# A change to a kernel

A Trainium2 kernel in raw Bass. Each change is traced through the code before it is run; then its result is given, and at the end why.

## The inputs

From the reference program:

~~~python
D_MODEL = 1024
BATCH = 1
SEQ = 256
DEPTH = 1
GRID_W = 64
D_MIX = D_MODEL
D_CONV = D_MIX // 2
D_ATTN = D_MIX - D_CONV
HEAD_DIM = 64
N_HEADS = D_ATTN // HEAD_DIM
CONV_WIDTH = 31
NA_ROWS = 8
NA_COLS = 16
D_FF = -(-8 * D_MODEL // (3 * 256)) * 256
D_IN = 2 * D_CONV + 3 * D_ATTN
EPS = 1e-6
DEPTH_2 = 2
CHUNK = 64
ATTN_WIDTH = D_MODEL // 2
ATTN_HEADS = ATTN_WIDTH // HEAD_DIM
ROPE_DIM = HEAD_DIM // 4
ROPE_THETA = 500000.0
IDX_HEADS = 4
IDX_DIM = 64
IDX_SCALE = (IDX_DIM ** -0.5) * (IDX_HEADS ** -0.5)
TOPK_MAX = 256
QBLOCK = 64
CONV_WIDTH_2 = D_MODEL // 2
CONV_GROUPS = 8
CONV_K = 3
N_BRANCH = 2
MLP_HIDDEN = 4 * D_MODEL
PROJ_SIZES = (ATTN_WIDTH, ATTN_WIDTH, ATTN_WIDTH, IDX_HEADS * IDX_DIM, IDX_DIM, IDX_HEADS,
              CONV_WIDTH_2, CONV_WIDTH_2, CONV_WIDTH_2, N_BRANCH * D_MODEL)
IN_COLS = sum(PROJ_SIZES)
_drawn_inputs = setup_inputs
def setup_inputs(seed=0):
    out = dict(first_inputs(seed))
    for name, value in second_inputs(seed + 1).items():
        if name != "x":
            out[name + "_2"] = value
    return out
def setup_inputs(seed=0):
    import zlib
    import numpy as np
    out = dict(_drawn_inputs(seed))
    spreads = {}
    factors = {'q_norm_g': 5.871,
     'k_norm_g': 7.095,
     'conv_ln_g': 2.86,
     'conv_ln_b': 3.057,
     'norm_final_2': 23.686,
     'rpb': 7.03,
     'norm2_g': 4.217,
     'norm_mix_2': 3.178,
     'norm_mlp_2': 9.408}
    for name, (base, spread) in spreads.items():
        noise = np.random.default_rng([zlib.crc32(name.encode()), seed]).standard_normal(out[name].shape)
        drawn = base * np.exp(spread * noise) if base else spread * noise
        out[name] = __import__('jax').numpy.asarray(drawn.astype(out[name].dtype))
    for name, factor in factors.items():
        out[name] = (out[name] * factor).astype(out[name].dtype)
    return out
~~~

## The kernel

This version passes the check below. Parts that the changes do not touch are left out, as marked.

~~~python
from contextlib import ExitStack, contextmanager
import numpy as np
import concourse.bass as bass
from concourse import mybir
F32 = mybir.dt.float32
F32R = mybir.dt.float32r
ALU = mybir.AluOpType
ACT = mybir.ActivationFunctionType
AX_X = mybir.AxisListType.X
P = 128
D = 1024
T = 256
NT = T // P
KD = D // P
HEADS, DH = 8, 64
DA = HEADS * DH
KA = DA // P
GRID_W, NA_ROWS, NA_COLS = 64, 8, 16
GRID_ROWS = T // GRID_W
TAPS = 31
RPB_COLS = 2 * NA_COLS - 1
# ... lines 22 to 28 left out
IDX_HEADS = 4
# ... lines 30 to 33 left out
SCALE = DH ** -0.5
IDX_SCALE = (64 ** -0.5) * (IDX_HEADS ** -0.5)
# ... lines 36 to 38 left out
COLS = 256
# ... lines 40 to 44 left out
L_CONV, L_ATTN, L_MIX, L_MLP = 22, 26, 30, 34
# ... lines 46 to 49 left out
L_TOKEN_COLS = [IQ0, 0, DA, 2 * DA]
L_COLS = [CC0, CC0 + 256, CH0, CH0 + 256, CB0, CB0 + 256] + [G0 + COLS * i for i in range(8)]
A_COLS = [512, 0, 768, 256]
A_TOKEN_COLS = [1024, 1536, 2048]
# ... lines 54 to 58 left out
L_FIRST = 8
A_TOKENS, A_FEATURES = 3, 4
L_TOKENS = L_FIRST // 2
L_FEAT = L_CONV - L_FIRST
POOL_LINKS = 23
SHIFTS = 4
SHIFT_CH = P // SHIFTS
# ... lines 66 to 100 left out
def build(nc, d):
# ... lines 102 to 108 left out
    skewed = bass.AP(tensor=d["skew"].tensor, offset=0,
                     ap=[[GRID_W * SKEW_RUN, HEADS], [SKEW_RUN, GRID_W], [1, SKEW_RUN]])
    half_cu = T + 2 * PAD + 1
    rows_cu = 2 * half_cu
    scratch = [bass.AP(tensor=d["skew"].tensor, offset=at, ap=[[rows_cu, P], [half_cu, 2], [1, half_cu]])
               for at in (HEADS * GRID_W * SKEW_RUN, 0)]
    w_in2, w_attn2, w_conv2 = per_layer("w_in_2"), per_layer("w_attn_out_2"), per_layer("w_conv_out_2")
    w_mix2, w_mup2, w_mdown2 = per_layer("w_mix_out_2"), per_layer("w_mlp_up_2"), per_layer("w_mlp_down_2")
    with ExitStack() as ctx:
# ... lines 118 to 134 left out
        kT = sb("kT", [P, KA, T])
        prob = sb("prob", [P, 2, NT * T])
# ... lines 137 to 140 left out
        ident = sb("ident", [P, P])
# ... lines 142 to 148 left out
        iw = sb("iw", [P, NT, IDX_HEADS])
# ... lines 150 to 163 left out
        wmask = sb("wmask", [P, GRID_ROWS, GRID_W], mybir.dt.bfloat16)
        ident16 = sb("ident16", [P, P], mybir.dt.bfloat16)
        rtmp = sb("rtmp", [P, 4, NT * HEADS * ROPE_HALF])
        itmp = sb("itmp", [P, 4, NT * IDX_HEADS * ROPE_HALF])
        uhi, ulo = uhl[:, :, 0:T], uhl[:, :, T:2 * T]
        xnt = xn[:].rearrange("p (t a) b -> p t (a b)", t=NT)
        expo = [xn[:, b, :].rearrange("p (t k) -> p t k", t=NT) for b in range(4)]
        iqtok = y[:, 0:2, :]
        iktok = y[:, 2, :].rearrange("p (t c) -> p t c", t=NT)
        iqT = prob[:, 0, :].rearrange("p (c t) -> p c t", c=2)
        ikT = prob[:, 1, 0:T]
# ... lines 175 to 178 left out
        gfin = qT[:].rearrange("p a b -> p (a b)")
        ff_e = [xn[:, 0, :], xn[:, 1, :]]
        ff_h = [xn[:, 2, :], xn[:, 3, :]]
        diag = rtmp[:, 0:2, :]
        spread = big[:].rearrange("p a b -> p (a b)")[:, HEADS * BIAS_ROW:HEADS * BIAS_ROW + HALF_GROUPS * SHIFTED]
        shifted = spread.rearrange("p (r x) -> p r x", r=HALF_GROUPS)
        mask32 = itmp[:, 0, 0:SHIFT_CH]
        crow = qtok[0:DVE_SETS * SHIFTS * KA, 0, 0:P]
        rq = itmp[:, 2, 0:16]
        kcol = itmp[:, 1, 0:DVE_SETS * SHIFTS * KA]
        kst = [v.rearrange("p a b -> p (a b)").rearrange("p (g r m) -> p g r m", g=TAP_SETS, r=2)
               for v in (cB[:, 0:2, :], cB[:, 2:4, :], wk[:], rtmp[:])]
        mlp_h = [xn[:, 0, :], xn[:, 1, :], xn[:, 2, :]]
        bias_run = big[:].rearrange("p a b -> p (a b)")[:, 0:HEADS * BIAS_ROW].rearrange("p (h x) -> p h x", h=HEADS)
# ... lines 193 to 199 stand in the diff
        w_lo = sem("w_lo")
        used = sem("used")
        x_in = [sem(f"x_in{h}") for h in range(2)]
        a_low = sem("a_low")
        a_sum = sem("a_sum")
        half_in = sem("half_in")
        half_hi = sem("half_hi")
        half_lo = sem("half_lo")
        par_in = sem("par_in")
        rope_in = sem("rope_in")
        skew_in = sem("skew_in")
        shift_out = sem("shift_out")
        bias_in = sem("bias_in")
        gfin_in = sem("gfin_in")
# ... lines 214 to 240 left out
        s_ps = sem("s_ps")
# ... lines 242 to 244 left out
        p_ps = sem("p_ps")
        p_T = sem("p_T")
# ... lines 247 to 299 left out
        def unit_size(layer, j):
            if layer and j < 2:
                return KD // 2 * IDXW
            return KA * COLS if layer and L_CONV <= j < L_MIX else UNIT
# ... lines 304 to 307 left out
        def rotate(eng, link, v, nh, tmp):
            x1, x2 = v[:, :, :, 0:ROPE_HALF], v[:, :, :, ROPE_HALF:2 * ROPE_HALF]
            cos = rope[:, :, 0:ROPE_HALF].unsqueeze(2).broadcast_to([P, NT, nh, ROPE_HALF])
            sin = rope[:, :, ROPE_HALF:2 * ROPE_HALF].unsqueeze(2).broadcast_to([P, NT, nh, ROPE_HALF])
# ... lines 312 to 323 left out
        def quarter_bank(i, c, layer):
            pair = ((acc[0], col[2]), (acc[2], col[3]), (acc[1], col[0] if layer else acc[0]),
                    (acc[3], col[1] if layer else acc[2]))[i]
            return pair[c // 2][:, c % 2 * P:c % 2 * P + P]
        def first_bank(f):
            return (acc + [col[2], col[3]] + acc)[f][:, 0:T]
        def chunk_count(k, i, c):
            return 16 * k + 4 * i + c + 1
        def feature_count(k, f):
            return chunk_count(k, 1 + 2 * (f // 4), f % 4)
        def bias(t, h):
            first = bias_run[:, h, (GRID_ROWS - 2 - 2 * t) * RPB_COLS:(GRID_ROWS - 2 - 2 * t) * RPB_COLS + 1]
            return bass.AP(tensor=first.tensor, offset=first.offset, ap=[first.ap[0], [RPB_COLS, GRID_ROWS], [1, GRID_W]])
        def mid(buf, s):
            return buf[:, 2 * s:2 * s + 2, :]
        def first_block(a):
            return isinstance(a, int) and a == 0
# ... lines 341 to 348 stand in the diff
        @block.sync
        def _(sp):
            def load(u, src, size=UNIT, free=...):
                free = u if free is ... else free
                if free is not None and not (isinstance(u.turns, int) and u.st < RING):
                    sp.wait_ge(w_lo, free.upto(RING))
                dst = raw[:, u.slot, 0:size].rearrange("p (k n) -> p k n", n=src.shape[-1])
                sp.dma_start(dst, src).then_inc(landed[u.slot], 16)
            for h in range(2):
                cs = slice(h * 512, h * 512 + 512)
                sp.dma_start(x[:, :, cs], d["x"][0].rearrange("(t p) n -> p t n", p=P)[:, :, cs]).then_inc(x_in[h], 16)
            first = w_in[:, :, A_COLS[0]:A_COLS[0] + COLS]
            into = raw[:, 0, :].rearrange("p (k n) -> p k n", n=COLS)
            sp.dma_start(into[:, 0:KD // 2, :], first[:, 0:KD // 2, :]).then_inc(half_in, 16)
            sp.dma_start(into[:, KD // 2:KD, :], first[:, KD // 2:KD, :]).then_inc(landed[0], 16)
# ... lines 364 to 381 left out
            for j in range(1, A_OUT):
                if j < len(A_COLS):
                    load(a_unit(j), w_in[:, :, A_COLS[j]:A_COLS[j] + COLS])
                else:
                    h, at = j % 2, A_TOKEN_COLS[j // 2 - 2]
                    load(a_unit(j), w_in[:, 4 * h:4 * h + 4, at:at + DA])
# ... lines 388 to 394 left out
                if j == 8:
                    shift_store(0)
                    rh, rw = d["rpb"].shape[2:]
                    runs = bass.AP(tensor=d["rpb"].tensor, offset=(NA_ROWS - GRID_ROWS) * rw + NA_COLS - 1,
                                   ap=[[rh * rw, HEADS], [-1, GRID_W], [1, SKEW_RUN]])
                    sp.dma_start(skewed, runs).then_inc(skew_in, 16)
                if j == 9:
                    shift(0)
                    sp.wait_ge(skew_in, 16)
                    for half in range(2):
                        at = (1 - half) * RPB_COLS
                        sp.dma_start(bias_run[half * GRID_W:half * GRID_W + GRID_W, :, 0:BIAS_RUN],
                                     skewed[:, :, at:at + BIAS_RUN].rearrange("h q x -> q h x")).then_inc(bias_in, 16)
# ... lines 408 to 416 left out
            with sp.Fori(0, LOOPS) as i:
                for q in range(2):
                    at = i * (2 * COLS) + (1 + q) * COLS
                    load(a_unit(A_FF + 2 + 3 * q, i), w_gate[:, :, bass.ds(at, COLS)])
                    load(a_unit(A_FF + 3 + 3 * q, i), w_up[:, :, bass.ds(at, COLS)])
                    load(a_unit(A_FF + 4 + 3 * q, i), w_down[:, bass.ds(i * 4 + 2 * q, 2), :])
            load(a_unit(A_UNITS - 1), w_down[:, 2 * FF_BLOCKS - 2:2 * FF_BLOCKS, :])
            with sp.Fori(0, LAYERS) as l:
                def of(w):
                    return w[:, bass.ds(l, 1)].rearrange("p l k n -> p (l k) n")
                for j in range(L_CONV):
                    h, at = j % 2, (L_TOKEN_COLS[j // 2] if j < L_FIRST else L_COLS[j - L_FIRST])
                    if j < L_FIRST:
                        n = IDXW if j < 2 else DA
                        load(l_unit(l, j), of(w_in2)[:, 4 * h:4 * h + 4, at:at + n], KD // 2 * n,
                             None if j == 2 else l_unit(l, 2 if j == 1 else j))
                    else:
                        load(l_unit(l, j), of(w_in2)[:, :, at:at + COLS])
                for at, w in ((L_CONV, w_conv2), (L_ATTN, w_attn2)):
                    for i in range(4):
                        load(l_unit(l, at + i), of(w)[:, :, COLS * i:COLS * i + COLS], KA * COLS)
# ... lines 438 to 454 left out
        def _(pe):
# ... lines 456 to 459 left out
            def token_half(u, h, banks, n=DA, k=None, between=None):
# ... lines 461 to 472 left out
                for t in range(NT):
                    for f in range(4):
                        mm = pe.matmul(banks[t][:, 0:n], uhi[:, 4 * h + f, t * P:t * P + P], wl[:, f, :],
                                       start=False, stop=h == 1 and f == 3)
                mm.then_inc(used, 1)
            def col_features(u, bank, hi_in, lo_in, kc=KD, between=None):
                for c in range(COLS // P):
                    for k in range(kc):
                        cs = slice(c * P, c * P + P)
                        mm = mm3(bank[:, c * T:c * T + T], whi_v(u)[:, k, cs], wlo_v(u)[:, k, cs],
# ... lines 483 to 485 left out
                mm.then_inc(used, 1)
            def wide_high(u, n, c, f):
                pe.matmul(col[2 * n + c][:], whi_v(u)[:, f, c * P:c * P + P], uhl[:, f, :], start=f == 0, stop=False)
            def wide_low(u, n):
                pe.wait_ge(w_lo, u.upto())
                for c in range(COLS // P):
                    for f in range(KD):
                        mm = pe.matmul(col[2 * n + c][:, 0:T], wlo_v(u)[:, f, c * P:c * P + P], uhl[:, f, 0:T],
                                       start=False, stop=f == KD - 1)
                mm.then_inc(used, 1)
# ... lines 496 to 514 left out
            def first_features(u):
                for h in range(2):
# ... lines 517 to 523 left out
                    for c in range(COLS // P):
                        for f in range(4 * h, 4 * h + 4):
                            mm = pe.matmul(col[c][:, 0:T], wlo_v(u)[:, f, c * P:c * P + P], uhl[:, f, 0:T],
                                           start=False, stop=f == KD - 1)
                mm.then_inc(used, 1)
            def rows_half(u, t, hi_in, lo_in, start, stop, between=None):
                for h in range(2):
                    if h == 1 and between:
                        between()
                    for c in range(2):
                        tok = slice(t * P, t * P + P)
                        cs = slice(h * 512, h * 512 + 512)
                        mm = mm3(acc[2 * t + h][:], hi_in[:, c, tok], lo_in[:, c, tok],
                                 whi_v(u, D)[:, c, cs], wlo_v(u, D)[:, c, cs], start and c == 0, stop and c == 1)
                return mm
# ... lines 539 to 541 left out
            def turn_quarter(k, i, layer=False):
                t, h = QUARTERS[i]
                pe.wait_ge(x_new, quarter_count(k, i))
                for c in range(4):
# ... lines 546 to 548 left out
                    tr = pe.transpose(quarter_bank(i, c, layer), x[:, t, f * P:f * P + P], ident[:])
                    if c % 2:
                        tr.then_inc(u_ps, 1)
            def last_rows(parts, k=None, ready=None, layer=False):
                for i, (t, h) in enumerate(FINAL if k is None else QUARTERS):
                    tok, cs = slice(t * P, t * P + P), slice(h * 512, h * 512 + 512)
                    for n, (u, hi_in, lo_in) in enumerate(parts):
                        if i == 0 and ready:
                            ready(n)
                        for c in range(2):
                            mm = mm3(acc[2 * t + h][:], hi_in[:, c, tok], lo_in[:, c, tok],
                                     whi_v(u, D)[:, c, cs], wlo_v(u, D)[:, c, cs], False, n == len(parts) - 1 and c == 1)
                        if i == 3:
                            mm.then_inc(used, 1)
                    if i < 3:
                        mm.then_inc(acc_ok, 1)
# ... lines 565 to 568 left out
            def spread_rn(bank, count):
                pe.wait_ge(diag_ok, count)
                for t in range(NT):
                    mm = pe.matmul(bank[:, t * P:t * P + P], ones[:], diag[:, t, :], start=True, stop=True)
                mm.then_inc(rb_ps, 1)
            def keep_warm(n, bank=col[0]):
                for _ in range(n):
                    pe.matmul(bank[:], zeros[:, 0:P], zeros[:], start=True, stop=True)
            def parameter_transposes():
                pe.wait_ge(par_in, 16)
                pe.transpose(col[0][:, 0:G_N], grow[0:G_N, :], ident[0:G_N, 0:G_N]).then_inc(par_ps, 1)
            def tap_transposes():
                pe.wait_ge(taps_in, 16 * (SHIFTS + 2))
                pe.transpose(acc[2][:, 0:TAP_SETS * GROUPS], krow[:], ident[:])
                n = DVE_SETS * SHIFTS * KA
                pe.transpose(acc[2][:, P:P + n], crow, ident[0:n, 0:n]).then_inc(kx_ps, 1)
            def turn(tok, n):
                for b in range(2):
                    bank = acc[2 * n + b]
                    for c in range(2):
                        for t in range(NT):
                            f = 2 * b + c
                            tr = pe.transpose(bank[:, c * T + t * P:c * T + t * P + P], tok[:, t, f * P:f * P + P], ident[:])
                    tr.then_inc(qk_ps, 1)
            def score_pair(a, p):
# ... lines 594 to 625 stand in the diff
                if p >= 1:
                    pe.wait_ge(o_lo, HEADS // 2 * a + p)
                for kt in range(NT):
                    t0 = 0 if kt * P < keys(a, 0) else P
                    for e in range(2):
                        off, h = DH * e, 2 * p + e
                        mm = pe.matmul(O_BANK[off:off + DH, t0:T], vtok[:, kt, h * DH:h * DH + DH],
                                       prob[:, e, kt * T + t0:kt * T + T], start=kt == 0, stop=kt == NT - 1)
                        if kt == NT - 1:
                            mm.then_inc(o_ps, 1)
            pe.wait_ge(consts, 4)
            keep_warm(WARM_START)
            parameter_transposes()
            for f in range(KD):
# ... lines 640 to 643 left out
                for t in range(NT):
                    tr = pe.transpose(first_bank(f)[:, t * P:t * P + P], x[:, t, f * P:f * P + P], ident[:])
                tr.then_inc(u_ps, 1)
            def first_scores():
                pe.wait_ge(wmask_ok, 5)
                score_pair(0, 0)
            def convolve(c):
                first = DVE_SETS if c < 2 else 0
                for g in range(first, TAP_SETS):
                    for q in range(SHIFTS):
                        mm = pe.matmul(CONV_BANK[c][SHIFT_CH * q:SHIFT_CH * q + SHIFT_CH, 0:T], kst[2 * (c % 2) + q // 2][:, g, q % 2, :],
                                       shifted[:, SHIFTS * (c % 2) + q, SHIFTS * g:SHIFTS * g + T], start=g == first, stop=g == TAP_SETS - 1)
                mm.then_inc(conv_ps, 1)
            for j in range(A_OUT):
# ... lines 658 to 670 left out
                elif j < 4:
                    wide_features(u, j % 2)
                else:
                    n = j // 2 % 2
                    token_half(u, j % 2, col[2 * n:2 * n + 2], between=first_scores if j == A_OUT - 1 else None)
                if j == 0:
                    tap_transposes()
                if j == 1:
                    spread_rn(acc[3], 1)
# ... lines 680 to 693 left out
            for p in range(HEADS // 2):
                if p + 1 < HEADS // 2:
                    score_pair(0, p + 1)
# ... lines 697 to 700 left out
                else:
                    value_pair(0, p - 1)
                if p < 2:
                    convolve(2 + p)
                    turn_probs(0, 2 * p)
                elif p == 2:
                    pe.wait_ge(conv_sb, KA)
                    pe.wait_ge(conv_dve, DVE_TAPS)
                    for c in range(KA):
                        mm = pe.matmul(MU[:, 0:T], ones[:], y[:, c, :], start=c == 0, stop=c == KA - 1)
                    mm.then_inc(ln_mu, 1)
                    turn_probs(0, 2 * p)
                turn_probs(0, 2 * p + 1)
                if p == 2:
                    pe.wait_ge(w_lo, a_unit(A_OUT).upto())
                    pe.wait_ge(o_lo, 2)
                    pe.wait_ge(s_max, HEADS)
                    first_rows(0, lambda: turn_probs(0, HEADS - 2))
            pe.wait_ge(ln_sq, 2)
            for c in range(KA):
                mm = pe.matmul(VAR[:, 0:T], ones[:], lnsq[:, c, :], start=c == 0, stop=c == KA - 1)
            mm.then_inc(ln_var, 1)
            value_pair(0, HEADS // 2 - 1)
            first_rows(1, lambda: pe.wait_ge(o_lo, HEADS // 2)).then_inc(used, 1)
# ... lines 725 to 734 left out
            spread_rn(acc[3], 2)
# ... lines 736 to 754 left out
            for l in range(LAYERS):
                k = 2 + 2 * l
                for j in range(L_CONV):
# ... lines 758 to 762 left out
                    if j < 2:
                        token_half(u, j, col[2:4], IDXW, k, None if j else lambda: turn_quarter(k, 3, True))
                    elif j < L_FIRST:
                        n = (j // 2 + 1) % 2
                        token_half(u, j % 2, col[2 * n:2 * n + 2])
                    else:
                        wide_features(u, (j + 1) % 2)
                    if j == 2:
                        spread_rn(acc[3], 3 + l)
                    if j == 3:
                        pe.wait_ge(idx_tok, 2 * l + 2)
                        for c in range(2):
                            for t in range(NT):
                                pe.transpose(acc[0][:, c * T + t * P:c * T + t * P + P],
                                             iqtok[:, t, c * P:c * P + P], ident[:])
                        for t in range(NT):
                            tr = pe.transpose(acc[1][:, t * P:t * P + P], iktok[:, t, :], ident[:])
                        tr.then_inc(idx_ps, 1)
# ... lines 781 to 791 stand in the diff
                        pe.wait_ge(rope_tok, 2 * l + 1)
                        turn(qtok, 0)
                    if j == 7:
                        pe.wait_ge(rope_tok, 2 * l + 2)
# ... lines 796 to 808 stand in the diff
                    pe.wait_ge(fevac, A_FEATURES + L_FEAT * l + (L_FEAT - 1 if i < 2 else L_FEAT))
                    if i == 0:
                        pe.wait_ge(c_lo, 3 + l)
                    col_features(u, col[(i + 2) % 4], mhi[:, 0:KA, :], mlo[:, 0:KA, :], KA)
                    if i == 0:
                        value_pair(1 + l, HEADS // 2 - 1)
                for i in range(4):
                    u = l_unit(l, L_ATTN + i)
                    pe.wait_ge(w_lo, u.upto())
                    pe.wait_ge(merge_rd, 8 * l + i + 1)
                    if i == 0:
                        pe.wait_ge(o_lo, HEADS // 2 * (2 + l))
                    col_features(u, col[(i + 2) % 4], mhi[:, KA:KD, :], mlo[:, KA:KD, :], KA)
                for i in range(4):
                    u = l_unit(l, L_MIX + i)
# ... lines 824 to 848 left out
        def _(act):
            chain = Chain(act, act_chain)
            def split(u, size=UNIT):
# ... lines 852 to 854 left out
                act.activation(whi[:, u.buf, 0:size], raw[:, u.slot, 0:size], ACT.Copy).then_inc(w_hi, 1)
            def raw_hi(k, gain, at, middle=None, layer=False):
                for i, (t, h) in enumerate(QUARTERS):
                    if i == 2 and middle:
                        middle()
                    for c in range(4):
# ... lines 861 to 863 left out
                        act.activation(uhi[:, f, t * P:t * P + P], quarter_bank(i, c, layer), ACT.Copy,
                                       scale=gain[:, at + f:at + f + 1]).then_inc(u_hi, 1)
# ... lines 866 to 869 left out
                else:
                    act.wait_ge(x_new, quarter_count(k, 3))
                for t in range(NT):
                    junk = xnt[:, t, :] if isinstance(k, int) and k == 0 else big[:, 4 * t:4 * t + 4, :].rearrange("p a b -> p (a b)")
                    act.activation(junk, x[:, t, :], ACT.Square, accum_out=ss[:, t:t + 1]).then_inc(sq_done, 1)
            def deviations(k):
                act.wait_ge(sq_done, NT * k + NT)
                act.activation(sd[:, 0:NT], ss[:, 0:NT], ACT.Sqrt, bias=eps[:, 0:1], scale=1.0 / D).then_inc(sd_done, 1)
            def spread_rn(bank, count):
                act.wait_ge(rb_ps, count)
                act.activation(rnb[:], bank[:, 0:T], ACT.Copy).then_inc(rb_sb, 1)
            def exps(a, h):
                act.wait_ge(s_max, HEADS * a + h + 1)
                for t in range(NT):
# ... lines 884 to 897 stand in the diff
            def evacuate_tokens(u, n, dst):
                act.wait_ge(used, u.upto())
                for t in range(NT):
                    out = act.activation(dst[:, t, :], col[2 * (n % 2) + t][:], ACT.Copy, scale=rn[:, t:t + 1])
                out.then_inc(evac, 1)
            def copy_turned(a, n, dst, gain=1.0):
                for b in range(2):
                    act.wait_ge(qk_ps, 4 * a + 2 * n + b + 1)
                    act.activation(dst[:, 2 * b:2 * b + 2, :], acc[2 * n + b][:].rearrange("p (c t) -> p c t", c=2),
                                   ACT.Copy, scale=gain).then_inc(qk_T, 1)
            act.dma_start(grow[0:G_N, :], d["params"][0:G_N, :]).then_inc(par_in, 16)
            def parameters():
                act.wait_ge(par_ps, 1)
                act.activation(gcol[:], col[0][:, 0:G_N], ACT.Copy).then_inc(par_sb, 1)
                act.activation(qg[:], col[0][:, G_QG:G_QG + 1], ACT.Copy, scale=SCALE).then_inc(par_sb, 1)
                act.wait_ge(par_sb, 2)
            def split_half(h):
                cs = slice(h * UNIT // 2, h * UNIT // 2 + UNIT // 2)
                act.wait_ge((half_in, landed[0])[h], 16)
                act.activation(whi[:, 0, cs], raw[:, 0, cs], ACT.Copy).then_inc((half_hi, w_hi)[h], 1)
            def low_part(j):
# ... lines 919 to 921 left out
                act.activation(vtok[:, j % 2, :].rearrange("p (c t) -> p c t", c=2), wide[j % 2][:, :, T:2 * T], ACT.Copy)\
# ... lines 923 to 926 left out
            for f in range(KD):
                act.wait_ge(u_ps, f + 1)
                act.activation(uhi[:, f, :], first_bank(f), ACT.Copy, scale=gcol[:, G_N1 + f:G_N1 + f + 1]).then_inc(u_hi, 2)
# ... lines 930 to 936 left out
            for j in range(A_OUT):
# ... lines 938 to 944 left out
                if j:
                    if j == 9:
                        copy_turned(0, 1, kT, gcol[:, G_KG:G_KG + 1])
# ... lines 948 to 950 left out
                if j == 6 or j == 8:
                    act.wait_ge(qss, n + 1)
                    act.activation(sd[:], ss[:], ACT.Sqrt, bias=eps[:, 0:1], scale=1.0 / DH).then_inc(qsd, 1)
# ... lines 954 to 957 left out
                if j == 0:
                    act.wait_ge(kx_ps, 1)
                    act.activation(kx[:], acc[2][:, 0:TAP_SETS * GROUPS], ACT.Copy).then_inc(kx_sb, 1)
                    act.activation(kcol, acc[2][:, P:P + DVE_SETS * SHIFTS * KA], ACT.Copy).then_inc(kx_sb, 1)
                elif j in (1, 3):
                    if j == 1:
                        spread_rn(acc[3], 1)
                    act.wait_ge(fevac, j)
                    act.activation(vtok[:, 0, :], vtok[:, 0, :], ACT.Sigmoid).then_inc(sig, 1)
                elif j in (5, 7, 9):
# ... lines 968 to 974 left out
            for p in range(HEADS // 2):
                h = 2 * p
                if h + 2 < HEADS:
                    exps(0, h + 2)
                if p >= 2:
                    o_split(0, p - 1)
                copy_probs(0, h)
                if p == 1:
                    o_split(0, 0)
                if p < 2:
                    exps(0, h + 3)
                copy_probs(0, h + 1)
# ... lines 987 to 995 left out
            o_split(0, 3)
# ... lines 997 to 1002 left out
            for p in range(2):
                act.wait_ge(c_ok, p + 1)
                act.activation(mhi[:, 2 * p:2 * p + 2, :], y[:, 2 * p:2 * p + 2, :], ACT.Copy).then_inc(c_hi, 1)
# ... lines 1006 to 1012 left out
            def gate_low(q, gate):
                act.wait_ge(used, gate.upto())
                act.activation(ff_e[q].rearrange("p (c t) -> p c t", c=2), wide[0][:, :, T:2 * T], ACT.Copy).then_inc(ff_b, 1)
# ... lines 1016 to 1018 left out
            def up_low(q, up):
                act.wait_ge(used, up.upto())
                act.activation(ff_e[1 - q].rearrange("p (c t) -> p c t", c=2), wide[1][:, :, T:2 * T], ACT.Copy).then_inc(ff_c, 1)
            def ff_split(h, s, count):
                act.wait_ge(ff_ok, count)
                act.activation(mid(mhi, s), h.rearrange("p (c t) -> p c t", c=2), ACT.Copy).then_inc(ff_hi, 1)
# ... lines 1025 to 1037 left out
            spread_rn(acc[3], 2)
# ... lines 1039 to 1048 left out
            with act.Fori(0, LAYERS) as l:
# ... lines 1050 to 1057 left out
                for j in range(L_CONV):
                    u = l_unit(l, j)
                    if j >= 14:
                        exps(1 + l, j - 14)
                    if j:
                        split(l_unit(l, j + 2), unit_size(True, j + 2))
                    if j == 3:
                        spread_rn(acc[3], 3 + l)
                    if j == 4:
                        act.wait_ge(idx_ps, l + 1)
                        act.activation(iqT, acc[0][:].rearrange("p (c t) -> p c t", c=2), ACT.Copy).then_inc(idx_T, 1)
                        act.activation(ikT, acc[1][:, 0:T], ACT.Copy).then_inc(idx_T, 1)
                    if j == 5:
                        act.wait_ge(lgt_ps, l + 1)
                        for h in range(IDX_HEADS):
                            act.activation(big[:, 2 * h:2 * h + 2, :], acc[h][:].rearrange("p (t k) -> p t k", t=NT),
                                           ACT.Relu).then_inc(lgt_sb, 1)
                    if j == 7:
# ... lines 1076 to 1083 stand in the diff
                            act.activation(iqtok[:, t, :], col[2 + t][:, 0:256], ACT.Copy, scale=rn[:, t:t + 1])
                            act.activation(iktok[:, t, 0:64], col[2 + t][:, 256:320], ACT.Copy, scale=rn[:, t:t + 1])
                            out = act.activation(iw[:, t, :], col[2 + t][:, 320:IDXW], ACT.Copy, scale=rni[:, t:t + 1])
                        out.then_inc(evac, 1)
                    elif j in (3, 5, 7):
                        evacuate_tokens(u, j // 2 + 1, (qtok, ktok, vtok)[j // 2 - 1])
                    elif j >= L_FIRST:
                        act.wait_ge(used, u.upto())
                        if j in (8, 10):
                            act.wait_ge(qk_ps, 4 * (1 + l) + j - 6)
                        act.activation(feature_dst(j), wide[(j + 1) % 2][:, :, T:2 * T], ACT.Copy).then_inc(flow, 1)
# ... lines 1095 to 1103 stand in the diff
                        o_split(1 + l, 3)
                        act.wait_ge(fevac, A_FEATURES + L_FEAT * l + L_FEAT)
                    if j < L_MIX:
                        f = 2 * (j - L_CONV) + (KD if j < L_ATTN else -KD)
                        act.activation(big[:, f:f + 2, :], big[:, f:f + 2, :], ACT.Sigmoid).then_inc(gate_ok, 1)
                    if j > L_ATTN and j <= L_MIX:
                        i = j - L_ATTN - 1
                        act.wait_ge(merge_rd, 8 * l + 4 + i + 1)
                        act.activation(uhi[:, 2 * i:2 * i + 2, :], big[:, 2 * i:2 * i + 2, :], ACT.Copy).then_inc(g_hi, 1)
                raw_hi(3 + 2 * l, lg, LG_MLP)
                done = FF_BLOCKS + MLP_BLOCKS * l
                def low_half(s, n, up):
                    act.wait_ge(used, up.upto())
                    act.activation(mlp_h[s].rearrange("p (c t) -> p c t", c=2), wide[n][:, :, T:2 * T], ACT.Copy).then_inc(ff_act, 1)
                split(l_unit(l, L_MLP + 1))
# ... lines 1119 to 1137 left out
            for i, (t, h) in enumerate(FINAL):
# ... lines 1139 to 1141 left out
                if h == 1:
# ... lines 1143 to 1148 left out
                    act.activation(xnt[:, t, 0:512], xnt[:, t, 0:512], ACT.Copy, scale=rn[:, 2 + t:3 + t]).then_inc(fin_act, 1)
        @block.vector
        def _(dve):
# ... lines 1152 to 1157 left out
            def residual(k, i, unit, scaled, order=QUARTERS):
# ... lines 1159 to 1164 left out
                if scaled:
                    add = dve.scalar_tensor_tensor(xq, acc[2 * t + h][:], rn[:, t:t + 1], xq, ALU.mult, ALU.add)
                else:
                    add = dve.tensor_tensor(xq, acc[2 * t + h][:], xq, ALU.add)
                add.then_inc(x_new, 1)
            def raw_norm(k, gain, at, unit, scaled, middle=None, layer=False):
                def lo(i):
                    t, h = QUARTERS[i]
                    tok = slice(t * P, t * P + P)
                    for c in range(4):
# ... lines 1175 to 1177 left out
                        dve.scalar_tensor_tensor(ulo[:, f, tok], quarter_bank(i, c, layer),
                                                 gain[:, at + f:at + f + 1], uhi[:, f, tok].bitcast(F32),
# ... lines 1180 to 1193 left out
            def inverse(count):
                dve.wait_ge(sd_done, count)
                link(dve.reciprocal(rn[:, 0:NT], sd[:, 0:NT]))
                for t in range(NT):
                    out = dve.tensor_scalar(diag[:, t, :], ident[:], rn[:, t:t + 1], float(DA), ALU.mult, ALU.mult)
                out.then_inc(diag_ok, 1)
            def softmax_max(a, h):
                dve.wait_ge(s_ps, HEADS * a + h + 1)
                if h >= 4:
                    dve.wait_ge(p_ps, HEADS * a + h - 3)
                dve.memset(apart[:], 0.0)
                for t in range(NT):
                    n = keys(a, t)
                    add = bias(t, h) if first_block(a) else wk[:, t, 0:n]
                    ins = dve.tensor_tensor_reduce(expo[h % 4][:, t, 0:n], S_BANK[h % 2][:, t * T:t * T + n], add, 1.0,
# ... lines 1209 to 1212 left out
            def softmax_norm(a, h):
                dve.wait_ge(s_exp, NT * (HEADS * a + h + 1))
                link(dve.reciprocal(rden[:, h % 4, :], den[:, h % 4, :]))
                for t in range(NT):
                    p = expo[h % 4][:, t, 0:keys(a, t)]
# ... lines 1218 to 1222 left out
            def o_split(a, p):
                dve.wait_ge(o_hi, HEADS // 2 * a + p + 1)
                dve.tensor_tensor(mlo[:, KA + p, :], O_BANK[:, 0:T], mhi[:, KA + p, :].bitcast(F32), ALU.subtract)\
                    .then_inc(o_lo, 1)
# ... lines 1227 to 1252 left out
            def scale_gate_a(i):
                v = vtok[:, 0, :].rearrange("p (c t) -> p c t", c=2)
                dve.wait_ge(a_sum, 2 * i + 1)
                dve.tensor_tensor(v, v, rnb[:].unsqueeze(1).broadcast_to([P, 2, T]), ALU.mult).then_inc(fevac, 1)
            def gated(i):
# ... lines 1258 to 1261 left out
                dve.tensor_tensor(cu[:, 2 * i:2 * i + 2, PAD:PAD + T], vtok[:, 1, :].rearrange("p (c t) -> p c t", c=2),
                                  rnb[:].unsqueeze(1).broadcast_to([P, 2, T]), ALU.mult).then_inc(glu, 1)
                dve.wait_ge(glu, i + 1)
            def tap_stationaries(half):
                if half == 0:
                    dve.wait_ge(kx_sb, 1)
                    dve.wait_ge(consts, 4)
                    for s in range(SHIFTS):
                        at = slice(SHIFT_CH * s, SHIFT_CH * s + SHIFT_CH)
                        ins = dve.tensor_copy(mask32[at, :], ident[at, at])
                    link(ins)
                kxv = kx[:].rearrange("p (g r) -> p g r", r=GROUPS)
                for n, out in enumerate(kst):
# ... lines 1275 to 1277 left out
                    ins = dve.tensor_tensor(out[:, g:TAP_SETS, :, :], kxv[:, g:TAP_SETS, r:r + 2].unsqueeze(3).broadcast_to(shape),
                                            mask32.unsqueeze(1).unsqueeze(1).broadcast_to(shape), ALU.mult)
# ... lines 1280 to 1291 left out
            def norm_probs(h):
                dve.wait_ge(s_exp, NT * (h + 1))
                link(dve.reciprocal(rden[:, h % 4, :], den[:, h % 4, :]))
                for t in range(NT):
                    ins = dve.tensor_scalar(expo[h % 4][:, t, :], expo[h % 4][:, t, :], rden[:, h % 4, t:t + 1], None, ALU.mult)
# ... lines 1297 to 1312 left out
            for j in range(A_OUT):
# ... lines 1314 to 1328 left out
                if j in (6, 8):
                    n = (j - 6) // 2
                    tok = (qtok, ktok)[n][:].rearrange("p t (h d) -> p (t h) d", d=DH)
                    dve.wait_ge(qsq, n + 1)
                    dve.tensor_reduce(ss[:], xn[:, 0:2, :].rearrange("p t (h d) -> p (t h) d", d=DH), AX_X, ALU.add)\
# ... lines 1334 to 1336 left out
                    dve.tensor_tensor(tok, tok, rq.unsqueeze(2).broadcast_to([P, NT * HEADS, DH]), ALU.mult)\
# ... lines 1338 to 1355 left out
            for p in range(HEADS // 2):
                for e in range(2):
                    h = 2 * p + e
                    norm_probs(h)
                    if h + 2 < HEADS:
# ... lines 1361 to 1365 left out
                if p >= 1:
                    o_split(0, p - 1)
                if p < 2:
                    conv_evac(2 + p)
                for c in range(2 if p == 2 else 0):
# ... lines 1371 to 1373 left out
                    dve.tensor_tensor(y[:, f, :], y[:, f, :], MU[:, 0:T].unsqueeze(1).broadcast_to([P, 2, T]), ALU.subtract)\
# ... lines 1375 to 1377 left out
            o_split(0, 3)
# ... lines 1379 to 1404 left out
            def gate_scale(q, count):
                e = ff_e[q].rearrange("p (c t) -> p c t", c=2)
                dve.wait_ge(ff_a, count)
                dve.tensor_tensor(e, e, rnb[:].unsqueeze(1).broadcast_to([P, 2, T]), ALU.mult).then_inc(ff_g, 1)
# ... lines 1409 to 1456 left out
            with chain.loop(LAYERS, LAYER_LINKS) as l:
                n0 = A_TOKENS + L_TOKENS * l
                def feature_evac(j):
# ... lines 1460 to 1464 left out
                    dve.tensor_tensor(dst, dst, rnb[:].unsqueeze(1).broadcast_to([P, 2, T]), ALU.mult).then_inc(fevac, 1)
# ... lines 1466 to 1471 left out
                for j in range(L_CONV):
# ... lines 1473 to 1480 left out
                    if j == 1:
                        dve.wait_ge(evac, n0 + 1)
                        rotate(dve, link, iqtok.rearrange("p t (h d) -> p t h d", d=64), IDX_HEADS, itmp).then_inc(idx_tok, 1)
# ... lines 1484 to 1487 left out
                    if j == 5:
                        for h in range(IDX_HEADS):
                            dve.wait_ge(lgt_sb, IDX_HEADS * l + h + 1)
                            for t in range(NT):
                                n = P * (t + 1)
                                out, lgt, wt = wk[:, t, 0:n], big[:, 2 * h + t, 0:n], iw[:, t, h:h + 1]
                                if h == 0:
                                    link(dve.tensor_scalar(out, lgt, wt, None, ALU.mult))
                                else:
                                    link(dve.scalar_tensor_tensor(out, lgt, wt, out, ALU.mult, ALU.add))
                        dve.memset(wk[0:CHUNK, 0, CHUNK:P], NOT_ADMISSIBLE)
                        dve.memset(wk[:, 0, P:T], 0.0)
                        link(dve.memset(wk[0:CHUNK, 1, P + CHUNK:T], NOT_ADMISSIBLE))
                    if 6 <= j < 10:
                        select(0, 2)
                        select(1, 1)
                    if 10 <= j < 12:
                        select(1, 2)
# ... lines 1506 to 1518 stand in the diff
                    if j == L_CONV:
                        o_split(1 + l, 3)
                    if L_ATTN < j <= L_MIX:
                        i = j - L_ATTN - 1
                        f = slice(2 * i, 2 * i + 2)
                        dve.wait_ge(g_hi, 4 * l + i + 1)
                        dve.tensor_tensor(ulo[:, f, :], big[:, f, :], uhi[:, f, :].bitcast(F32), ALU.subtract)\
                            .then_inc(g_lo, 1)
                    if j < L_ATTN:
                        i = j - L_CONV
                        g = big[:, KD + 2 * i:KD + 2 * i + 2, :]
                        dve.wait_ge(gate_ok, 8 * l + i + 1)
                        dve.wait_ge(used, l_unit(l, j).upto())
                        dve.tensor_tensor(g, col[(i + 2) % 4][:].rearrange("p (c t) -> p c t", c=2), g, ALU.mult).then_inc(merge_rd, 1)
                    elif j < L_MIX:
# ... lines 1534 to 1537 left out
                        link(dve.tensor_tensor(m, col[(i + 2) % 4][:].rearrange("p (c t) -> p c t", c=2), m, ALU.mult))
# ... lines 1539 to 1589 left out
        def _(pool):
# ... lines 1591 to 1593 left out
            link(pool.memset(ident[:], 0.0))
            pool.affine_select(out=ident[:], in_=ident[:], compare_op=ALU.not_equal, fill=1.0, base=0,
                               pattern=[[-1, P]], channel_multiplier=1).then_inc(consts, 1)
            link(pool.memset(wmask[:], 0.0))
            n, half = GRID_W - NA_COLS, NA_COLS // 2
            for i, p0 in enumerate((0, GRID_W)):
                v = wmask[p0:p0 + GRID_W, :, :]
# ... lines 1601 to 1608 left out
            pool.tensor_copy(ident16[:], ident[:]).then_inc(wmask_ok, 1)
            pool.wait_ge(rope_in, 16)
            with chain.loop(LAYERS, POOL_LINKS) as l:
                n0 = A_TOKENS + L_TOKENS * l
                for n, tok in enumerate((qtok, ktok)):
                    pool.wait_ge(evac, n0 + 2 + n)
                    rotate(pool, link, tok[:].rearrange("p t (h d) -> p t h d", d=DH), HEADS, rtmp).then_inc(rope_tok, 1)
# ... lines 1616 to 1619 left out
                for w in range(CONV_K):
                    for c in range(KA):
                        tap = lg[:, LG_CONV + w * KA + c:LG_CONV + w * KA + c + 1]
                        out = y[:, c, :] if w == 0 else tmp[c % 2]
                        link(pool.tensor_tensor(out, cu[:, c, w:w + T], tap.broadcast_to([P, T]), ALU.mult))
# ... lines 1625 to 1638 left out
def parameter_rows(inputs):
    def rows(a):
        return np.asarray(a).reshape(-1, P)
    qk = [np.tile(np.asarray(inputs[name])[0], P // DH)[None] for name in ("q_norm_g", "k_norm_g")]
# ... lines 1643 to 1645 left out
def kernel(**inputs):
# ... lines 1647 to 1659 left out
    d["skew"] = nc.dram_tensor("skew", (HEADS, 2 * GRID_ROWS - 1, GRID_W, GRID_W), F32).ap()
    build(nc, d)
    return run(nc, [arrays], core_ids=[0]).results[0]["out"]
~~~

## The check

Each version is built for the chip and then run in the instruction-level simulator with its race detector on. The run must end, and the outputs must be finite and agree with the reference within bounds. A version can fail by a data race, a semaphore race, a deadlock, NaN or inf, wrong values, a read of memory that it has not written, or a refusal by the build. The simulator fills memory that was never written with NaN and refuses most reads of bytes that still belong to an earlier tile.

## Change 1, to the kernel above

~~~diff
--- before.py
+++ after.py
@@ -193,7 +193,7 @@
         acc = [ctx.enter_context(nc.psum_tensor(f"acc{i}", [P, 512], F32)) for i in range(4)]
         wide = [ctx.enter_context(nc.psum_tensor(f"wide{i}", [P, 2, 512], F32)) for i in range(2)]
         col = [wide[i // 2][:, i % 2, :] for i in range(4)]
-        S_BANK, T_BANK, O_BANK = (acc[0], acc[1]), acc[2], acc[3]
+        S_BANK, O_BANK = (acc[0], acc[1]), acc[3]
         MU, VAR, CONV_BANK = col[1], col[2], (acc[2], acc[3], col[2], col[0])
         landed = [sem(f"landed{i}") for i in range(RING)]
         w_hi = sem("w_hi")
@@ -341,8 +341,14 @@
         def feature_dst(j):
             return (cC, cH, cB)[(j - 8) // 2][:, 2 * (j % 2):2 * (j % 2) + 2, :] if j < 14 else \
                 big[:, 2 * (j - 14):2 * (j - 14) + 2, :]
-        def t_bank(a, h):
-            return (acc[2], col[3])[h % 2] if first_block(a) else T_BANK
+        def turned_probs(a, h, kt, t0, t1):
+            if first_block(a):
+                at, bank = kt * T, (acc[2], col[3])[h % 2]
+            elif h % 2 == 0:
+                at, bank = kt * T, acc[2]
+            else:
+                at, bank = (T, acc[3]) if kt == 0 else (T - P, acc[2])
+            return bank[:, at + t0 * P:at + t1 * P]
         def keys(a, t):
             return T if first_block(a) else P * (t + 1)
         block = ctx.enter_context(nc.Block())
@@ -594,32 +600,27 @@
                 pe.wait_ge(qk_T, 4 * a + 4)
                 if p >= 1:
                     pe.wait_ge(s_max, HEADS * a + 2 * p)
+                for e in range(2 if first_block(a) else 0):
+                    pe.matmul(S_BANK[e][:].rearrange("p (t k) -> p t k", t=NT), ident16[:],
+                              wmask[:].rearrange("p r c -> p (r c)").unsqueeze(1).broadcast_to([P, NT, T]),
+                              start=True, stop=False)
                 for t in range(NT):
                     n = keys(a, t)
                     for e in range(2):
                         off = DH * e
                         mm = pe.matmul(S_BANK[e][:, t * T:t * T + n], qT[off:off + DH, p, t * P:t * P + P],
-                                       kT[off:off + DH, p, 0:n], start=True, stop=not first_block(a))
-                        if t == NT - 1 and not first_block(a):
-                            mm.then_inc(s_ps, 1)
-                    for e in range(2 if first_block(a) else 0):
-                        mm = pe.matmul(S_BANK[e][:, t * T:t * T + n], ident16[:], wmask[:].rearrange("p r c -> p (r c)"),
-                                       start=False, stop=True)
+                                       kT[off:off + DH, p, 0:n], start=not first_block(a), stop=not first_block(a) or t == NT - 1)
                         if t == NT - 1:
                             mm.then_inc(s_ps, 1)
             def turn_probs(a, h):
                 pe.wait_ge(p_ok, HEADS * a + h + 1)
-                if first_block(a):
-                    if h >= 2:
-                        pe.wait_ge(p_T, HEADS * a + h - 1)
-                elif h >= 1:
-                    pe.wait_ge(p_T, HEADS * a + h)
+                if h >= 2:
+                    pe.wait_ge(p_T, HEADS * a + h - 1)
                 for kt in range(NT):
                     for t in range(NT):
                         if kt * P >= keys(a, t):
                             continue
-                        tr = pe.transpose(t_bank(a, h)[:, kt * T + t * P:kt * T + t * P + P],
-                                          expo[h % 4][:, t, kt * P:kt * P + P], ident[:])
+                        tr = pe.transpose(turned_probs(a, h, kt, t, t + 1), expo[h % 4][:, t, kt * P:kt * P + P], ident[:])
                 tr.then_inc(p_ps, 1)
             def value_pair(a, p):
                 pe.wait_ge(p_T, HEADS * a + 2 * p + 2)
@@ -781,11 +782,12 @@
                     if j == 4:
                         pe.wait_ge(idx_T, 2 * l + 2)
                         pe.wait_ge(rb_sb, 3 + l)
-                        for h in range(IDX_HEADS):
-                            off = 64 * (h % 2)
+                        for p in range(IDX_HEADS // 2):
                             for t in range(NT):
-                                mm = pe.matmul(acc[h][:, t * T:t * T + T], iqT[off:off + 64, h // 2, t * P:t * P + P],
-                                               ikT[off:off + 64, :], start=True, stop=True)
+                                for e in range(2):
+                                    off = 64 * e
+                                    mm = pe.matmul(acc[2 * p + e][:, t * T:t * T + T], iqT[off:off + 64, p, t * P:t * P + P],
+                                                   ikT[off:off + 64, :], start=True, stop=True)
                         mm.then_inc(lgt_ps, 1)
                     if j == 6:
                         pe.wait_ge(lgt_sb, IDX_HEADS * l + IDX_HEADS)
@@ -796,13 +798,14 @@
                         turn(ktok, 1)
                     if j == 13:
                         score_pair(1 + l, 0)
-                    if j >= 14:
-                        h = j - 14
-                        if h % 2 == 1 and h + 1 < HEADS:
-                            score_pair(1 + l, (h + 1) // 2)
-                        turn_probs(1 + l, h)
-                        if h % 2 == 0 and h >= 2:
-                            value_pair(1 + l, h // 2 - 1)
+                    if j >= 14 and j % 2 == 1:
+                        p = (j - 15) // 2
+                        if p + 1 < HEADS // 2:
+                            score_pair(1 + l, p + 1)
+                        if p >= 1:
+                            value_pair(1 + l, p - 1)
+                        turn_probs(1 + l, 2 * p)
+                        turn_probs(1 + l, 2 * p + 1)
                 for i in range(4):
                     u = l_unit(l, L_CONV + i)
                     pe.wait_ge(w_lo, u.upto())
@@ -884,14 +887,14 @@
                     p = expo[h % 4][:, t, 0:keys(a, t)]
                     act.activation(p, p, ACT.Exp, bias=nmx[:, h % 4, t:t + 1], accum_out=den[:, h % 4, t:t + 1]).then_inc(s_exp, 1)
             def copy_probs(a, h):
-                act.wait_ge(p_ps, HEADS * a + h + 1)
+                act.wait_ge(p_ps, HEADS * a + (h if first_block(a) else h // 2 * 2 + 1) + 1)
                 if h >= 2:
                     act.wait_ge(o_ps, HEADS * a + h - 1)
                 if first_block(a):
-                    act.activation(prob[:, h % 2, :], t_bank(a, h)[:], ACT.Copy).then_inc(p_T, 1)
+                    act.activation(prob[:, h % 2, :], turned_probs(a, h, 0, 0, 2 * NT), ACT.Copy).then_inc(p_T, 1)
                 else:
-                    act.activation(prob[:, h % 2, 0:T], T_BANK[:, 0:T], ACT.Copy)
-                    act.activation(prob[:, h % 2, T + P:2 * T], T_BANK[:, T + P:2 * T], ACT.Copy).then_inc(p_T, 1)
+                    act.activation(prob[:, h % 2, 0:T], turned_probs(a, h, 0, 0, 2), ACT.Copy)
+                    act.activation(prob[:, h % 2, T + P:2 * T], turned_probs(a, h, 1, 1, 2), ACT.Copy).then_inc(p_T, 1)
             def o_split(a, p):
                 act.wait_ge(o_ps, HEADS * a + 2 * p + 2)
                 act.activation(mhi[:, KA + p, :], O_BANK[:, 0:T], ACT.Copy).then_inc(o_hi, 1)
@@ -1076,8 +1079,8 @@
                         copy_turned(1 + l, 0, qT, SCALE)
                     if j == 8:
                         copy_turned(1 + l, 1, kT)
-                    if j % 2 == 1 and j >= 17:
-                        o_split(1 + l, (j - 17) // 2)
+                    if j in (18, 20):
+                        o_split(1 + l, (j - 18) // 2)
                     if j == 1:
                         act.wait_ge(used, u.upto())
                         for t in range(NT):
@@ -1095,9 +1098,12 @@
                     if j == 18:
                         act.wait_ge(c_ok, 3 + l)
                         act.activation(mhi[:, 0:KA, :], y[:], ACT.Copy).then_inc(c_hi, 1)
-                    if j >= 14:
+                    if j >= 14 and j % 2 == 1:
+                        copy_probs(1 + l, j - 15)
                         copy_probs(1 + l, j - 14)
                 for j in range(L_CONV, L_MLP):
+                    if j == L_CONV:
+                        o_split(1 + l, 2)
                     if j < L_MLP - 1:
                         split(l_unit(l, j + 2), unit_size(True, j + 2))
                     if j == L_CONV:
@@ -1506,13 +1512,14 @@
                     if j == 12:
                         dve.tensor_scalar(wk[:], wk[:], -2e38, OUTSIDE, ALU.is_ge, ALU.mult).then_inc(mask_ok, 1)
                         dve.wait_ge(mask_ok, l + 1)
-                    if j % 2 == 1 and j >= 17:
-                        o_split(1 + l, (j - 17) // 2)
+                    if j in (18, 20):
+                        o_split(1 + l, (j - 18) // 2)
                     if j == 19:
                         dve.wait_ge(c_hi, 3 + l)
                         dve.tensor_tensor(mlo[:, 0:KA, :], y[:], mhi[:, 0:KA, :].bitcast(F32), ALU.subtract).then_inc(c_lo, 1)
                 for j in range(L_CONV, L_MLP):
                     if j == L_CONV:
+                        o_split(1 + l, 2)
                         feature_evac(L_CONV - 1)
                     if j < L_MLP - 1:
                         split(l_unit(l, j + 2), unit_size(True, j + 2))
~~~

### Trace

1. The hunks in order.
 - Bank names: `T_BANK` is dropped; S_BANK = acc[0], acc[1] and O_BANK = acc[3] stay.
 - `turned_probs` replaces `t_bank`. For the layer, odd heads now use acc[3] and part of acc[2].
 - `score_pair`: in block 0 the mask matmul comes first and covers 512 columns. `turn_probs`: the p_T wait becomes h-1 in both cases.
 - Index logits: loop order becomes p, t, e over acc[0..3], lgt_ps.
 - PE j>=14: the work is paired on odd j.
 - `copy_probs`: the p_ps count becomes that of the pair; sources come from `turned_probs`.
 - ACT: o_split moves to j 18, 20 and L_CONV; both copies are made on odd j.
 - DVE: o_split moves to 18, 20 and L_CONV.

2. Layout for the layer (T=256, P=128). Even h: kt=0 gives acc[2][0:256]; kt=1, t=1 gives 256+128 to 512, so acc[2][384:512]. Odd h: kt=0 gives acc[3][256:512]; kt=1 has `at = T - P` = 128, so t=1 lands at acc[2][256:384]. `kt * P >= keys(a, t)` skips kt=1, t=0. The four regions are disjoint, and O_BANK uses only acc[3][0:256]. The copies read `(a,h,0,0,2)` and `(a,h,1,1,2)`: the same ranges. Block 0 reads `0, 0, 2 * NT`, columns 0 to 512 of its own bank, as written.

3. Does a transpose into acc[3] spoil a value accumulation there? By the Trainium skill's PSUM page, a first_mm clears written bits of the bank, not data. In `value_pair` the kt=0 and kt=1 matmuls of both heads follow one another with no transpose between them, and the heads occupy different quadrants (partitions 0-63, 64-127). A later transpose may clear bits, but the sums stay in 0:256. No damage.

4. First trips on the PE, with a = 1, so 8a = 8. j=13: score_pair 0. j=15: score_pair 1 (s_max 10), turn 0 (p_ok 9), turn 1 (p_ok 10) into acc[2] and acc[3]. Earlier acc[2] and acc[3] content was the turned k, read before qk_T reached 4a+4, awaited in score_pair. ACT at j=15 runs `copy_probs` 0 and 1; both wait p_ps >= 10, so ACT does not read acc[2] while turn 1 still writes it.

5. j=17: score_pair 2 (s_max 12), value_pair 0 with p_T >= 10, so both copies of the first pair have finished reading acc[2] and acc[3] before PE writes acc[3]. Then turn 2 and turn 3. Could ACT's o_split 0 read acc[3] while turn 3 writes it? o_ps reaches 10 before turn 3. But ACT is FIFO and its j=17 copies wait p_ps >= 12, which is turn 3's count; o_split sits at j=18, behind them. Moving it from 17 to 18 is what separates the two.

6. j=19, the middle: value_pair 1 waits `o_lo, HEADS // 2 * a + p` = 5, after ACT's and DVE's reads of pair 0, and p_T >= 12, after copies 2 and 3. Then turns 4 and 5. ACT copies 4 and 5, then o_split 1 at j=20. j=21: value_pair 2 waits o_lo 6 and p_T 14; turns 6 and 7 follow; ACT copies 6 and 7 at 21, then o_split 2 at L_CONV. PE then runs value_pair 3 (o_lo 7, p_T 16), and o_split 3 comes after the split.

7. ACT and DVE both read acc[3], and reads from two engines in one bank collide too. DVE's o_split p waits o_hi, so it follows ACT's. ACT's next acc[3] read is an odd copy, whose transpose stands behind the next value_pair and its o_lo wait; for pair 2, ACT's o_split 3 needs o_ps 16 from value_pair 3, behind o_lo 7. Ordered in every trip.

8. Reuse of prob: copy h waits o_ps >= 8a+h-1. h=2 needs 9 (head 0 of value_pair 0), h=3 needs 10. Value 0 is issued before turn 2, so the count arrives. iqT and ikT, aliases of prob, were read by logits at j=4, far before j=15. The removed stronger p_T wait (h) protected a single acc[2] region; now turn 2 comes after value_pair 0, which demands p_T 10, covering both copies.

9. Deadlock. `softmax_max` for h>=4 waits p_ps >= 8a+h-3: h=4 needs 9 and h=5 needs 10 (PE j=15), h=6 needs 11 and h=7 needs 12 (PE j=17). score_pair 3 at j=19 wants s_max 14, heads 4 and 5, which need only j=15 turns and score_pair 2. Odd turns keep their old step; even ones come one step later, and nothing above wants them sooner. The call sites of softmax_max and softmax_norm in the layer are left out. The old odd-step order, ACT's exps before o_split with DVE's o_split in the same step, is shifted by one whole step here.

10. End of that chain: PE's first L_CONV unit waits fevac L_FEAT-1, available before DVE's `o_split(1 + l, 2)`. That o_split needs o_hi from ACT, which needs o_ps 14 from PE j=21. value_pair 3 then gets o_lo 7, and `o_split(1 + l, 3)` follows on both engines. The ring closes forward. Counts are kept: eight p_T, four o_hi and four o_lo per block.

11. Block 0 mask: ident16 as stationary, wmask flattened to [128,256], broadcast to [128,2,256]; output 512 fp32, one bank. start=True sets all 512 columns, then score matmuls with start=False add to each half. Both t halves used the same mask before. s_ps rises on t=1 for e=0, then e=1; nothing writes S_BANK[e] after its increment. Columns 0:256 see no stop=True, but the Trainium skill's PSUM page says last_mm behaves as 0x0, and `wide_high` likewise leaves T:2T unstopped. wmask_ok 5 still precedes through first_scores. Addition order changes only rounding.

12. Row tiles: qT halves at partitions 0 and 64 write acc[0] and acc[1] respectively, different banks. Logits: acc[2p+e] with off 64*e equals the old h//2, h%2 mapping; each bank receives one row tile. The last matmul still carries lgt_ps.

13. `first_block(a)`: PE's l comes from range, so a=1+l is never 0; ACT's is not an int. Any use of `T_BANK` in left-out lines is not visible.

14. Weighing: no race, lost wait or bad index appears. The riskiest access is turn 3/5/7 writing acc[3] next to the output sums; it is closed by the pair-wide p_ps wait ahead of ACT's later o_split, and by `pe.wait_ge(o_lo, HEADS // 2 * a + p)`. The forecast is a pass.

Verdict before the run: it passes the check (chance of passing: 88 in 100).

### Result

The version passed the check. It also gave the right result on a Trainium2 chip.

## Why change 1 passed

A near version failed with a data race:

~~~text
PsumBankConflict: PSUM bank conflict (core 0): Activation READ(acc2) and the earlier PE WRITE(acc2) both use PSUM bank 2, partitions 0-31, and nothing orders them: the earlier instruction is PE instruction #2083 and engine Activation is only synchronized with PE instructions through #2080.
Prior Instruction I-2351 :  PE Matmult out=[dt.float32@acc2_set+256:[[512, 128], [1, 128]]] in=[dt.float32@ident_set:[[128, 128], [1, 128]], dt.float32@xn_set+896:[[2048, 128], [1, 128]]] start_tensor_calc=True stop_tensor_calc=True is_transpose=True tile_size=(128, 128) tile_position=(0, 0)  update:S[p_ps]++1
[cut]
~~~

From that version to this one:

~~~diff
--- before.py
+++ after.py
@@ -888,5 +888,5 @@
                     act.activation(p, p, ACT.Exp, bias=nmx[:, h % 4, t:t + 1], accum_out=den[:, h % 4, t:t + 1]).then_inc(s_exp, 1)
             def copy_probs(a, h):
-                act.wait_ge(p_ps, HEADS * a + h + 1)
+                act.wait_ge(p_ps, HEADS * a + (h if first_block(a) else h // 2 * 2 + 1) + 1)
                 if h >= 2:
                     act.wait_ge(o_ps, HEADS * a + h - 1)
~~~

In the layer both heads of a pair now hold parts of one PSUM bank, acc[2], at the same time. Through `turned_probs`, an even head lands in acc[2] columns 0:256 and 384:512. An odd head lands in acc[3] columns 256:512 and, by `(T - P, acc[2])`, in acc[2] columns 256:384. The columns are disjoint, but the Trainium skill's PSUM page says collisions go by bank and quadrant, not by address.

The PE issues `turn_probs(1 + l, 2 * p)` and then the odd turn with no wait for the even copy between them. So ACT must not read acc[2] until the odd turn has also finished. The line that ensures this is `(h if first_block(a) else h // 2 * 2 + 1) + 1`: for a = 1, head 0 waits for p_ps 10 instead of 9.

The near version waited for `HEADS * a + h + 1`. Its message names a transpose to `acc2_set+256` from `xn_set+896`. That offset is 512 + 384: `expo` buffer 1, t = 1, kt = 1, an odd head's last transpose. ACT was synchronized only through #2080, three instructions before #2083, and an odd layer turn has three transposes. The message does not name the head of the ACT read, but the repair changes only the wait of the layer's even heads, so it is an even head's copy.

In the other direction, `value_pair` waits on p_T for both copies before the next turns.

The trace in hindsight. The forecast was right. Step 4 decided it: ACT waits "p_ps >= 10, so ACT does not read acc[2] while turn 1 still writes it", exactly what the near version lacked. Step 8 closed the reverse order with p_T 10.

Step 14 ranked the acc[3] writes beside the output sums as riskiest; the near version broke on acc[2], which step 4 had already closed.

Step 9 rested on the left-out softmax call sites, and step 10 on left-out calls of `feature_evac`. The clean simulator run settles those deadlock doubts for the simulator, and step 13's doubt over an old name in left-out lines. The chip result is a separate report of a right result.

To carry over. When two producers' outputs are packed into disjoint columns of one PSUM bank, check that a reader of either part waits for every write to that bank that may still be in flight, not just for its own part.
